# A change to a kernel

A Trainium2 kernel in Tile. Each change is traced through the code before it is run; then its result is given, and at the end why.

## The inputs

From the reference program:

~~~python
D_MODEL = 2048
BATCH = 1
SEQ = 256
DEPTH = 1
DEC_BATCH = 8
DEC_SEQ = 8
PAST_LEN = 2048
PAGE_SIZE = 128
MIX_WIDTH = D_MODEL
LRU_WIDTH = MIX_WIDTH // 2
LRU_BLOCKS = 8
LRU_BLOCK = LRU_WIDTH // LRU_BLOCKS
CONV_WIDTH = 4
LRU_C = 8.0
RWKV_WIDTH = MIX_WIDTH - LRU_WIDTH
RWKV_HEAD = 64
RWKV_HEADS = RWKV_WIDTH // RWKV_HEAD
DECAY_LORA = 64
A_LORA = 64
G_LORA = 160
SHIFT_WIDTH = 3 * RWKV_WIDTH + DECAY_LORA + A_LORA + G_LORA
P_TOTAL = 2 * LRU_WIDTH + SHIFT_WIDTH
RWKV_SPLITS = [RWKV_WIDTH, 2 * RWKV_WIDTH, 3 * RWKV_WIDTH,
               3 * RWKV_WIDTH + DECAY_LORA, 3 * RWKV_WIDTH + DECAY_LORA + A_LORA]
DECAY_SCALE = math.exp(-0.5)
N_MEM = 256
X_HEADS = 4
X_HEAD_DIM = D_MODEL // X_HEADS
D_FF = 4 * D_MODEL
LN_EPS = 1e-5
GN_EPS = 64e-5
ALPHA = (2 * DEPTH) ** 0.25
BETA = (8 * DEPTH) ** -0.25
kernel_name = "hymba_rglru_rwkv7_memxattn_step"
~~~

The reference program's inputs, by name, type and shape:

~~~text
x_prompt: float32 [1, 256, 2048]
x_sample: float32 [8, 8, 2048]
mem_prompt: float32 [1, 256, 2048]
cache_mem_k: float32 [1, 8, 256, 4, 512]
cache_mem_v: float32 [1, 8, 256, 4, 512]
state_lru_h: float32 [1, 8, 1024]
state_lru_conv: float32 [1, 8, 3, 1024]
state_rwkv_S: float32 [1, 8, 16, 64, 64]
state_rwkv_shift: float32 [1, 8, 3360]
w_in: float32 [1, 2048, 5408]
lru_conv_w: float32 [1, 4, 1024]
lru_conv_b: float32 [1, 1024]
lru_wa: float32 [1, 8, 128, 128]
lru_ba: float32 [1, 1024]
lru_wx: float32 [1, 8, 128, 128]
lru_bx: float32 [1, 1024]
lru_L: float32 [1, 1024]
rwkv_mu: float32 [1, 3360]
rwkv_w0: float32 [1, 1024]
rwkv_w_up: float32 [1, 64, 1024]
rwkv_a0: float32 [1, 1024]
rwkv_a_up: float32 [1, 64, 1024]
rwkv_g_up: float32 [1, 160, 1024]
rwkv_k_k: float32 [1, 1024]
rwkv_k_a: float32 [1, 1024]
rwkv_r_k: float32 [1, 16, 64]
rwkv_ln_w: float32 [1, 1024]
rwkv_ln_b: float32 [1, 1024]
w_out: float32 [1, 2048, 2048]
ln1_g: float32 [1, 2048]
ln1_b: float32 [1, 2048]
xa_wq: float32 [1, 2048, 2048]
xa_wk: float32 [1, 2048, 2048]
xa_wv: float32 [1, 2048, 2048]
xa_wo: float32 [1, 2048, 2048]
ln2_g: float32 [1, 2048]
ln2_b: float32 [1, 2048]
mlp_w1: float32 [1, 2048, 8192]
mlp_w2: float32 [1, 8192, 2048]
ln3_g: float32 [1, 2048]
ln3_b: float32 [1, 2048]
~~~

## The kernel

This version passes the check below. Parts that the changes do not touch are left out, as marked.

~~~python
import math
from contextlib import ExitStack
import numpy as np
import concourse.bass as bass
import concourse.tile as tile
from concourse import mybir
F32 = mybir.dt.float32
F32R = mybir.dt.float32r
AF = mybir.ActivationFunctionType
ALU = mybir.AluOpType
AX = mybir.AxisListType
PSUM = bass.MemoryType.PSUM
DRAM = bass.MemoryType.DRAM
D = 2048
NTOK = 320
NP = 256
# ... lines 17 to 20 left out
DECAY = math.exp(-0.5)
# ... lines 22 to 26 left out
WIN_TILES = []
# ... lines 28 to 30 left out
def _groups(n, first):
    g, m = [], 0
    while m < n:
        s = first if m == 0 else 1
        g.append((m, s))
        m += s
    return g
G_IN = _groups(len(WIN_TILES) - 2, 4) + [(len(WIN_TILES) - 2, 2)]
G_SQ = _groups(16, 4)
G_V = [(0, 4), (4, 4), (8, 4), (12, 4)]
# ... lines 41 to 50 stand in the diff
    p = np.arange(128)
    c[:, C_BO:C_BO + 128] = (p[:, None] // 64 == p[None, :] // 64)
    c[:, C_ONE:C_ONE + 128] = 1.0
    t = np.arange(64)
    low = (t[:, None] > t[None, :]).astype(np.float32)
    same = (t[:, None] // 8 == t[None, :] // 8).astype(np.float32)
    up, upi = low.T, low.T + np.eye(64, dtype=np.float32)
# ... lines 58 to 65 stand in the diff
for _name, _w in (("mu", 27), ("w0", 8), ("a0", 8), ("kk", 8), ("ka", 8), ("rk", 8), ("lnw", 8), ("lnb", 8),
                  ("cw0", 8), ("cw1", 8), ("cw2", 8), ("cw3", 8), ("cb", 8), ("ba", 8), ("bx", 8), ("lam", 8),
                  ("g1", 16), ("b1", 16), ("g2", 16), ("b2", 16), ("g3", 16), ("b3", 16),
                  ("h0", 64), ("sh", 216), ("cv", 192)):
    VEC[_name] = _n
    _n += _w
# ... lines 72 to 94 stand in the diff
        n = 1
        for d in out.shape[1:]:
            n *= d
# ... lines 98 to 115 stand in the diff
        end = max(self.free[e], t) + c
        self.free[e] = end
        if self.cur is not None:
            self.cur.t = end + 0.1
    def pick(self, n, costs):
        t = self.clock if self.cur is None else max(self.clock, self.cur.t)
        return min(costs, key=lambda e: max(self.free[e], t) + costs[e][0] + costs[e][1] * n)
    def dma(self, t=2.5):
        if self.cur is not None:
            self.cur.t = max(self.clock, self.cur.t) + t
    def add(self, gen, name=None, after=0.0, eng=None):
        self.tasks.append(Task(gen, name, self.clock + after, eng is None, eng))
    def run(self, gen, name=None):
        task = Task(gen, name, self.clock)
        self.tasks.append(task)
        self.step(task)
# ... lines 132 to 134 left out
        prev, self.cur = self.cur, task
# ... lines 136 to 144 left out
        self.cur = prev
# ... lines 146 to 172 left out
PE = "PE"
# ... lines 174 to 177 left out
        eng, e, sch = self._x
# ... lines 179 to 184 left out
class Stream:
    def __init__(self, nc, sch, A, tt, raw, hp, lp, srcs, ahead_load, ahead_conv):
        self.nc, self.sch, self.A, self.tt = nc, sch, A, tt
# ... lines 188 to 193 left out
        sch.poll = self.poll
# ... lines 195 to 214 left out
        cur, self.sch.cur = self.sch.cur, None
        self.A.copy(h, t)
        self.sch.cur = cur
# ... lines 218 to 220 left out
    def get(self, i):
        while self.n_load < min(len(self.srcs), i + 1 + self.al):
            self.load()
        while self.n_conv < min(self.n_load, i + 1 + min(i, self.ac)):
            self.conv()
        self.poll(i)
        return self.c.pop(i)
def body(ctx, tc, I, O):
    nc = tc.nc
    ctx.enter_context(tc.manual_schedule())
    sch = Sched()
    V, A, G, T = (Eng(e, n, sch) for e, n in ((nc.vector, "V"), (nc.scalar, "A"), (nc.gpsimd, "G"), (nc.tensor, "T")))
    mult, add, sub, mx = ALU.mult, ALU.add, ALU.subtract, ALU.max
    def cols(ap):
        n = 1
# ... lines 236 to 248 stand in the diff
    rawp = ctx.enter_context(tc.tile_pool(name="wraw", bufs=4))
    hp = ctx.enter_context(tc.tile_pool(name="wh", bufs=3))
    lp = ctx.enter_context(tc.tile_pool(name="wl", bufs=3))
    psp = ctx.enter_context(tc.tile_pool(name="ps", bufs=8, space=PSUM))
# ... lines 253 to 267 stand in the diff
        return E[:, DER[name] + i:DER[name] + i + w]
    sh_out = cst.tile([128, 27, 9], F32, name="sh_out")
    cv_out = cst.tile([128, 8, 9, 3], F32, name="cv_out")
    h_out = cst.tile([128, 8, 9], F32, name="h_out")
    srcs = []
    base = {}
    def reg(key, name, i0, n):
        base[key] = len(srcs)
        srcs.extend(I[name][i0 + i] for i in range(n))
# ... lines 277 to 288 left out
    def mm_piece(i, p, g, act, N, ps, after=None):
# ... lines 290 to 304 left out
    def mm_group(first, g, act, N, after=None):
        ps = [ax() for _ in range(g)]
# ... lines 307 to 318 left out
    class Act:
# ... lines 320 to 344 left out
        def put(self, kt, raw):
            h, l = self(kt)
            A.copy(h, raw)
            tt(l, raw, h.bitcast(F32), sub)
# ... lines 349 to 352 left out
    def derive():
        V.tensor_scalar(der("w0h", 0, 8), vec("w0", 0, 8), 0.5, None, op0=mult)
# ... lines 355 to 366 stand in the diff
        A.activation(t0, lam, AF.Abs)
        A.activation(t0, t0, AF.Exp, scale=-1.0)
        yield
        V.tensor_scalar(t1, t0, 2.0, None, op0=add)
        V.reciprocal(t1, t1)
        V.tensor_mul(t0, t0, t1)
        V.tensor_mul(t1, t0, t0)
        V.memset(t2, 1.0 / 17.0)
        for k in range(7, -1, -1):
            V.tensor_mul(t2, t2, t1)
            V.tensor_scalar(t2, t2, 1.0 / (2 * k + 1), None, op0=add)
            if k % 2:
                yield
        V.tensor_mul(t2, t2, t0)
        V.tensor_scalar(t3, lam, -1.0, 0.0, op0=mult, op1=mx)
        V.scalar_tensor_tensor(t3, t2, 2.0, t3, op0=mult, op1=add)
        V.tensor_scalar(der("sp8", 0, 8), t3, LRU_C, None, op0=mult)
        V.tensor_scalar(der("nsp8", 0, 8), t3, -LRU_C, None, op0=mult)
    mk = drp.tile([16, 128, NP], F32, name="mk")
    mv = drp.tile([128, 2, D], F32, name="mv")
    with ExitStack() as mx_ctx:
        tp = mx_ctx.enter_context(tc.tile_pool(name="tmp", bufs=NTMP))
# ... lines 389 to 396 stand in the diff
            nc.sync.dma_start(t, I["x"][kt // 2][:, kt % 2, :])
            if kt % 2 and st.n_load < 4:
# ... lines 399 to 412 stand in the diff
        for kt in range(1, 4):
# ... lines 414 to 420 stand in the diff
        bx = [drp.tile([45 * MS], F32, name=f"bx{i}") for i in range(2)]
        for i in range(2):
            nc.gpsimd.dma_start(bx[i][0:40960].rearrange("(p n) -> p n", p=128), d1)
            nc.gpsimd.dma_start(bx[i][40960:40960 + 5760].rearrange("(p n) -> p n", p=128), d1[:, :45])
        def blocks(t, h):
# ... lines 426 to 466 stand in the diff
            return ap.rearrange("p a s -> p (a s)")
        def loras(p):
            LW[p] = p2.tile([128, 128], F32, name="lw")
# ... lines 470 to 485 stand in the diff
            lw = LW.pop(p)
            k2 = tmp()
            A.activation(k2, zk, AF.Square, scale=vec("kk", p))
            pw, pa = ax(), ax()
# ... lines 490 to 547 stand in the diff
                             MU[:, 0:1].to_broadcast([128, 4, 2, 64]))
            sch.cur.t -= 1.0
# ... lines 550 to 560 stand in the diff
                V.tensor_mul(GM[:, i, 4], p4[i][:, 0:128].rearrange("p (a t) -> p a t", a=2), MU[:, 1])
            inv = {}
            sch.add(invert(p, GM, inv), ("inv", p), 0.5)
# ... lines 564 to 582 stand in the diff
                for h in HS:
                    mm(pv[h, c * 64:c * 64 + 64], zv[h, c * 64:c * 64 + 64], ident[h, h])
            yield
            for i, h in enumerate(HS):
                copy(UV[h, :, i, :], pv[h, :256].rearrange("p (c i) -> p c i", c=4))
            bk_used.add(p)
            lg = p2.tile([128, 2, 128], F32, name="lg")
            nc.sync.dma_start(lg, I["lora"][p, :, 1:3])
            S0 = p2.tile([128, 8, 64], F32, name="S0")
            nc.sync.dma_start(S0, I["S0"][p])
            while "XT" not in inv:
                yield 1.0
            XT = inv["XT"]
            smp = {}
            sch.add(sample(p, S0, AR, XT, GM, B4, UV4, PT, smp), ("smp", p))
            yield PE
            po = ax()
# ... lines 600 to 615 stand in the diff
                for i, o in enumerate(HS[::-1]):
                    copy(UV[o, c, i, :], pr[o, 64:128])
                yield PE
                for i, h in enumerate(HS):
                    mm(pr[h, 128:192], BT[:, c, 64 * i:64 * i + 64], UV[:, c, i, :])
                Sn = p2.tile([128, 64], F32, name="S")
                if c:
# ... lines 623 to 633 stand in the diff
            o = tmp()
            A.copy(o[:, :NP], po[:, :NP])
# ... lines 636 to 665 stand in the diff
            yield
            for h in range(2):
                nc.sync.dma_start(blocks(bm[b], h), GM[HS[1 - h], h, :, 0, :])
            sch.dma()
            Mp = p1.tile([40, 16, 16], F32, name="Mp")
            Xp = p1.tile([40, 16, 16], F32, name="Xp")
            tt = p1.tile([40, 64], F32, name="tt")
            yield
# ... lines 674 to 692 stand in the diff
            sch.dma()
            yield
            Xn = p1.tile([128, 5, 64], F32, name="Xn")
            for h in range(2):
                nc.sync.dma_start(Xn[HS[1 - h]], blocks(bx[b], h))
            sch.dma()
            XT = p2.tile([128, 5, 64], F32, name="XT")
            yield
            V.transpose(XT.rearrange("p c s -> p (c s)"), Xn.rearrange("p c s -> p (c s)"))
            yield PE
            Q = [slice(32 * g, 32 * g + 32) for g in range(4)]
# ... lines 704 to 724 stand in the diff
            for c in range(5):
                for g in (0, 2):
                    mm(pz[Q[g + 1], c * 32:c * 32 + 32], GM[Q[g], 1 - g // 2, c, 0, 32:64], Xn[Q[g], c, 0:32])
            Z = p1.tile([128, 5, 32], F32, name="Z")
            for g in (1, 3):
                copy(Z[Q[g]], pz[Q[g], 0:160].rearrange("p (c s) -> p c s", c=5))
            yield PE
            px = ax()
            for c in range(5):
                for g in (0, 2):
                    mm(px[Q[g], c * 32:c * 32 + 32], Z[Q[g + 1], c, :], XT[Q[g + 1], c, 32:64])
# ... lines 736 to 739 left out
            res["XT"] = XT
        def sample(p, S0, AR, XT, GM, B4, UV, PT, res):
            RO = p1.tile([128, 2, 64], F32, name="RO")
            ro = ax()
            for b in range(8):
                for h in HS:
                    mm(ro[h, b * 16:b * 16 + 16], S0[h, b, :], AR[h, 4, :, b * 8:b * 8 + 8])
            yield
            copy(RO.rearrange("p a (b t) -> p a b t", t=8),
                 ro[:, 0:128].rearrange("p (b a t) -> p a b t", a=2, t=8))
            yield PE
# ... lines 751 to 756 stand in the diff
            yield PE
            for o in HS:
                mm(pr[o, 64:128], XT[o, 4, :], R[o, :])
            for i, o in enumerate(HS[::-1]):
                copy(UV[o, i], pr[o, 64:128])
            yield
            um = [p1.tile([128, 8, 64], F32, name=f"um{i}") for i in range(2)]
            for i in range(2):
                tt(um[i], UV[:, i:i + 1, :].to_broadcast([128, 8, 64]),
                                BM.unsqueeze(2).to_broadcast([128, 8, 64]), mult)
            sch.cur.t -= 2.0
# ... lines 768 to 776 stand in the diff
            pu = ax()
            for i, h in enumerate(HS):
                mm(pu[h, :], B4[:, i, :], um[i].rearrange("p b i -> p (b i)"))
# ... lines 780 to 782 left out
            tt(S0, S0, PT[:, 4:12].unsqueeze(2).to_broadcast([128, 8, 64]), mult)
            nc.gpsimd.dma_start(O["Ss"][p], S0)
        lru = {}
        def lru_load(i):
            if i < 8:
                lru["w", i] = p2.tile([128, 2, 128], F32, name="lruw")
                nc.sync.dma_start(lru["w", i], I["lru_w"][i])
        def lru_task(i, ue):
            lw = lru.pop(("w", i))
# ... lines 792 to 798 stand in the diff
            xc = tmp()
# ... lines 800 to 820 stand in the diff
            A.activation(ta, r, AF.Tanh, scale=der("sp8", i))
            A.activation(r, a, AF.Square)
# ... lines 823 to 829 stand in the diff
            r0 = r[:, NP:NTOK].rearrange("p (b t) -> p b t", t=8)[:, :, 0]
            t8 = p1.tile([128, 8], F32, name="t8")
            tt(t8, a0, vec("h0", 8 * i, 8), mult)
            tt(r0, r0, t8, add)
            G.memset(a0, 0.0)
# ... lines 835 to 842 stand in the diff
            q = r
# ... lines 844 to 853 stand in the diff
        z = {}
        def on_win(m, ps):
            kind, i = WIN_TILES[m]
            if m == 4:
                sch.drain("der")
            if kind == "c":
# ... lines 860 to 871 stand in the diff
                    sch.add(rwkv(i, z.pop(("r", i)), z.pop(("k", i)), z.pop(("v", i))), ("rwkv", i), 2.0)
# ... lines 873 to 879 stand in the diff
                G.memset(ue[:, 0:3], 0.0)
                G.tensor_copy(us[:, :, 0:3], vec("cv", 24 * i, 24).rearrange("p (b t) -> p b t", t=3))
                sch.drain(("lru", i - 1))
                sch.add(lru_task(i, ue), ("lru", i), 1.0)
            else:
                u = tmp()
                A.copy(u, ps[:, :NTOK])
                lru["u", i] = u
        lru_load(0)
        def mem_prod(kt):
            t = tmp(NP)
            nc.sync.dma_start(t, I["mem"][kt // 4][:, kt % 4, :])
            Mm.put(kt, t)
        Mm = Act(U[0:8], NP, prod=mem_prod)
        linear("w_in", G_IN, X, NTOK, on_win, lambda kt: Mm.need(kt) if kt % 4 == 3 and kt < 15 else None)
        def on_k(m, ps):
            t = tmp(NP)
            A.copy(t, ps[:, :NP])
            nc.gpsimd.dma_start(mk[m], t)
# ... lines 899 to 904 stand in the diff
        nc.gpsimd.dma_start(O["shift"], sh_out)
        nc.gpsimd.dma_start(O["conv"], cv_out)
        nc.gpsimd.dma_start(O["lru_h"], h_out)
    def v_group(g, first, pool):
        ps = [ax() for _ in range(2)]
        for p in range(8):
            h, l = st.get(first + p)
# ... lines 912 to 921 left out
            t = pool.tile([128, 2, 256], F32, name=("pr", "prs", "prT", "prTs")[2 * (g % 2) + m])
# ... lines 923 to 926 left out
    class Norm:
        def __init__(self, pool, gname, bname, dt):
# ... lines 929 to 931 left out
            self.cb = pool.tile([128, NTOK], F32, name="cb", bufs=1)
# ... lines 933 to 1032 left out
    RU = [lambda n, i=i: rp.tile([128, 4, n], F32R, tag=f"r{i}", name=f"r{i}") for i in range(8)]
    with ExitStack() as c:
        wp = c.enter_context(tc.tile_pool(name="n1", bufs=2, reuse_waits="tile"))
        sp = c.enter_context(tc.tile_pool(name="soft", bufs=1, reuse_waits="tile"))
# ... lines 1037 to 1119 left out
        def attend_prompt(h, q):
# ... lines 1121 to 1140 left out
            pr = sp.tile([128, 2, 256], F32, name="pr")
# ... lines 1142 to 1149 left out
            pt = ax()
# ... lines 1151 to 1158 left out
            prL = sp.tile([128, 2, 256], F32R, name="pr")
            V.tensor_sub(prL, pt.rearrange("p (m t) -> p m t", m=2), prT.bitcast(F32))
            yield PE
            for d2 in range(2):
                pa = ax()
# ... lines 1164 to 1177 left out
        def attend_sample(h, q):
# ... lines 1179 to 1189 left out
            pr = sp.tile([128, 2, 256], F32, name="prs")
            yield from softmax(ps, pr, "mxs")
            yield PE
            pt = ax()
# ... lines 1194 to 1201 left out
            for g2 in range(2):
                pa = ax()
# ... lines 1204 to 1212 left out
                pt = ax()
# ... lines 1214 to 1260 left out
        ps = [ax() for _ in range(6)]
# ... lines 1262 to 1269 left out
        for _ in n2.finish():
            pass
        X2 = Act(RU)
# ... lines 1273 to 1311 left out
        for _ in n3.finish():
# ... lines 1313 to 1323 left out
def _layout(a):
# ... lines 1325 to 1332 left out
    codes = np.zeros((D, 384), f)
    codes[:, :288] = w[:, base + 3072:]
    tiles = {"x": 0, "g": 1024, "r": base, "k": base + 1024, "v": base + 2048}
    cols = [codes[:, i * 128:i * 128 + 128] if k == "c" else w[:, tiles[k] + i * 128:tiles[k] + i * 128 + 128]
# ... lines 1337 to 1357 left out
    cv = a["cache_mem_v"][0].reshape(8, 2, 128, 4, 512)
    r["cache_v"] = cv.transpose(3, 0, 2, 1, 4)
    mu = np.zeros((27 * 128,), f)
    mu[:3360] = a["rwkv_mu"][0]
    sh = np.zeros((8, 27 * 128), f)
# ... lines 1363 to 1383 left out
def _unlayout(o):
# ... lines 1385 to 1390 left out
    cv = o["conv"].transpose(2, 3, 1, 0).reshape(9, 3, 1024)
    Sp = o["Sp"].reshape(16, 64, 64).transpose(0, 2, 1).reshape(1, 1, 16, 64, 64)
    Ss = o["Ss"].reshape(16, 64, 8, 64).transpose(2, 0, 3, 1).reshape(1, 8, 16, 64, 64)
    sh = o["shift"].transpose(2, 1, 0).reshape(9, 27 * 128)[:, :3360]
    out = (yp, ys, mk, mv, h[None, :1], cv[None, :1], Sp, sh[None, :1], h[None, 1:], cv[None, 1:], Ss, sh[None, 1:])
    return tuple(np.ascontiguousarray(x, dtype=np.float32) for x in out)
def kernel(**inputs):
# ... lines 1398 to 1401 left out
    I = {k: nc.dram_tensor("in_" + k, x.shape, mybir.dt.from_np(x.dtype), kind="ExternalInput").ap()
# ... lines 1403 to 1408 left out
~~~

## The check

Each version is built for the chip and then run in the instruction-level simulator with its race detector on. The run must end, and the outputs must be finite and agree with the reference within bounds. A version can fail by a data race, a semaphore race, a deadlock, NaN or inf, wrong values, a read of memory that it has not written, or a refusal by the build. The simulator fills memory that was never written with NaN and refuses most reads of bytes that still belong to an earlier tile. Tile gives a tile its slot at its first write; tiles of one tag take their slots in the order in which the code first writes them, while other ready work may be reordered; a deadlock over slots is found when the kernel is built.

## Change 1, to the kernel above

~~~diff
--- before.py
+++ after.py
@@ -41,10 +41,12 @@
 G_1 = _groups(16, 1)
 G_WK = _groups(16, 2)
 G_WO = [(0, 4), (4, 2)] + [(m, 1) for m in range(6, 16)]
-C_ID, C_BO, C_ONE, C_SEL, C_MU = 0, 128, 256, 384, 384 + 320
+C_ID, C_ONE, C_SEL, C_BO = 0, 128, 256, 256 + 512
+C_MU = C_BO + 128
 C_BM = C_MU + 256
-C_MB = C_BM + 8
-C_N = C_MB + 64
+C_CEN = C_BM + 8
+C_ODD = C_CEN + 128
+C_N = C_ODD + 1
 def _const_block():
     c = np.zeros((128, C_N), np.float32)
     c[:, C_ID:C_ID + 128] = np.eye(128)
@@ -58,8 +60,11 @@
     mu = np.stack([np.stack([up, upi], 1), np.stack([up * same, upi * same], 1)], 1)
     c[:, C_MU:C_MU + 256] = np.tile(mu.reshape(64, 256), (2, 1))
     c[:, C_BM:C_BM + 8] = (p[:, None] % 64 // 8 == np.arange(8)[None, :])
-    off = (t[:, None] // 32 == t[None, :] // 32) & (t[:, None] // 16 < t[None, :] // 16)
-    c[:, C_MB:C_MB + 64] = np.tile(off, (2, 1))
+    for j in range(4):
+        c[32 * j, C_SEL + 128 * j:C_SEL + 128 * j + 64] = 1.0
+        c[32 * j + 16, C_SEL + 128 * j + 64:C_SEL + 128 * j + 128] = 1.0
+    c[:, C_CEN:C_CEN + 128] = np.eye(128) - c[:, C_BO:C_BO + 128] / 64
+    c[:, C_ODD] = p % 32 >= 16
     return c
 VEC = {}
 _n = 0
@@ -72,23 +77,25 @@
 NVEC = _n
 DER = {}
 _n = 0
-for _name, _w in (("w0h", 8), ("a0h", 8), ("ka2", 8), ("ka1", 8), ("nba", 8), ("bxh", 8), ("sp8", 8), ("nsp8", 8),
-                  ("t0", 8), ("t1", 8), ("t2", 8), ("t3", 8), ("eps", 1), ("geps", 1), ("mdec", 1), ("pdec", 1)):
+for _name, _w in (("w0h", 8), ("a0h", 8), ("ka2", 8), ("ka1", 8), ("kkh", 8), ("sp8", 8), ("nsp8", 8),
+                  ("t0", 8), ("t1", 8), ("t2", 8), ("t3", 8), ("eps", 1), ("geps", 1), ("mdec", 1)):
     DER[_name] = _n
     _n += _w
 NDER = _n
-NTMP = 20
+NTMP = 18
 NPB = 3
 MARGIN = 0.3
 QUEUE = 1.2
 NKV = 8
 TB = 80
+TABLE = {AF.Exp: (0,), AF.Tanh: (0, 2), AF.Sigmoid: (2,), AF.Sqrt: (3,)}
 class Sched:
     def __init__(self):
         self.clock = 0.0
         self.free = {"V": 0.0, "A": 0.0, "G": 0.0}
         self.tasks = []
         self.cur = None
+        self.table = 0
         self.poll = lambda: None
     def account(self, e, op, a, k):
         out = a[0] if a else k["out"]
@@ -98,18 +105,24 @@
         if e == "T":
             m = a[1].shape[-1]
             if a[1].dtype == F32R:
-                c = max(n / 2400.0, 0.107)
+                c = (n + 32) / 2400.0
             else:
-                c = max(m / 128 * 0.214, 4 * n / 2400.0)
-                c *= 0.3 if m <= 32 else 0.75 if m <= 64 else 1.0
+                c = max(m / 128 * 0.107, 4 * n / 2400.0)
+                c *= 0.3 if m <= 32 else 0.55 if m <= 64 else 1.0
             self.clock += c
             if self.cur is not None:
                 self.cur.t = max(self.cur.t, self.clock + 0.2)
             return
         if e == "V":
-            c = 0.06 + 5.5e-3 * n if op == "reciprocal" else 0.12 + 1.06e-3 * n
+            c = (0.06 + 6.5e-3 * n if op == "reciprocal" else 0.12 + 2.3e-3 * n if op == "tensor_tensor_scan" else
+                 0.15 + 1.05e-3 * n)
         elif e == "A":
-            c = 0.22 + 0.75e-3 * n
+            c = 0.2 + 0.85e-3 * n
+            f = TABLE.get(a[2]) if op == "activation" else None
+            if f is not None:
+                if self.table not in f:
+                    self.table = f[0]
+                    c += 1.3
         else:
             c = 0.15 + 2.1e-3 * n
         t = self.clock if self.cur is None else max(self.clock, self.cur.t)
@@ -236,13 +249,14 @@
         for d in ap.shape[1:]:
             n *= d
         return n
+    pool_wait = [6.0]
     def copy(out, in_):
-        if sch.pick(cols(out), {"V": (0.12, 1.06e-3), "A": (0.22, 0.75e-3)}) == "V":
+        if sch.pick(cols(out), {"V": (0.15, 1.05e-3), "A": (0.2, 0.85e-3)}) == "V":
             V.tensor_copy(out, in_)
         else:
             A.copy(out, in_)
     def tt(out, a, b, op):
-        e = sch.pick(cols(out), {"V": (0.12, 1.06e-3), "G": (0.15, 2.1e-3)})
+        e = sch.pick(cols(out), {"V": (0.15, 1.05e-3), "G": (0.15 + pool_wait[0], 2.3e-3)})
         (V if e == "V" else G).tensor_tensor(out, a, b, op=op)
     cst = ctx.enter_context(tc.tile_pool(name="cst", bufs=1))
     up = ctx.enter_context(tc.tile_pool(name="units", bufs=1))
@@ -253,15 +267,11 @@
     drp = ctx.enter_context(tc.tile_pool(name="dr", bufs=1, space=DRAM))
     def ax():
         return psp.tile([128, 512], F32, name="ps")
-    K = cst.tile([128, C_N], F32, name="K")
+    K = cst.tile([128, C_BO], F32, name="K")
     W = cst.tile([128, NVEC], F32, name="W")
     E = cst.tile([128, NDER], F32, name="E")
     ident = K[:, C_ID:C_ID + 128]
-    bones = K[:, C_BO:C_BO + 128]
     ones = K[:, C_ONE:C_ONE + 128]
-    MU = K[:, C_MU:C_MU + 256].rearrange("p (c a t) -> p c a t", c=2, a=2)
-    BM = K[:, C_BM:C_BM + 8]
-    MB = K[:, C_MB:C_MB + 64]
     def vec(name, i, w=1):
         return W[:, VEC[name] + i:VEC[name] + i + w]
     def der(name, i=0, w=1):
@@ -355,12 +365,10 @@
         V.tensor_scalar(der("a0h", 0, 8), vec("a0", 0, 8), 0.5, None, op0=mult)
         V.tensor_scalar(der("ka2", 0, 8), vec("ka", 0, 8), 0.5, None, op0=mult)
         V.tensor_scalar(der("ka1", 0, 8), vec("ka", 0, 8), -0.5, 1.0, op0=mult, op1=add)
-        V.tensor_scalar(der("nba", 0, 8), vec("ba", 0, 8), -1.0, None, op0=mult)
-        V.tensor_scalar(der("bxh", 0, 8), vec("bx", 0, 8), 0.5, None, op0=mult)
+        V.tensor_scalar(der("kkh", 0, 8), vec("kk", 0, 8), -0.5, None, op0=mult)
         V.memset(der("eps"), LN_EPS)
         V.memset(der("geps"), GN_EPS)
         V.memset(der("mdec"), -0.5 * DECAY)
-        V.memset(der("pdec"), 0.5 * DECAY)
         yield
         lam = vec("lam", 0, 8)
         t0, t1, t2, t3 = (der(f"t{i}", 0, 8) for i in range(4))
@@ -389,8 +397,20 @@
         pp = mx_ctx.enter_context(tc.tile_pool(name="pair", bufs=NPB))
         p2 = mx_ctx.enter_context(tc.tile_pool(name="pair2", bufs=2))
         p1 = mx_ctx.enter_context(tc.tile_pool(name="one", bufs=1))
+        KM = p1.tile([128, C_N - C_BO], F32, name="KM")
+        def km_(c, n):
+            return KM[:, c - C_BO:c - C_BO + n]
+        bones, CEN, BM, ODD = km_(C_BO, 128), km_(C_CEN, 128), km_(C_BM, 8), km_(C_ODD, 1)
+        MU = km_(C_MU, 256).rearrange("p (c a t) -> p c a t", c=2, a=2)
+        omu = p1.tile([128, 27], F32, name="omu")
+        shm = p1.tile([128, 27, 8], F32, name="shm")
+        def derive0():
+            mu = vec("mu", 0, 27)
+            V.tensor_scalar(omu, mu, -1.0, 1.0, op0=mult, op1=add)
+            V.tensor_tensor(shm, vec("sh", 0, 216).rearrange("p (j b) -> p j b", b=8),
+                            mu.unsqueeze(2).to_broadcast([128, 27, 8]), op=mult)
         def tmp(n=NTOK):
-            return tp.tile([128, 352], F32, name="t")[:, :n]
+            return tp.tile([128, 356], F32, name="t")[:, :n]
         xr = {}
         def x_tile(kt):
             xr[kt] = t = tmp()
@@ -399,14 +419,15 @@
                 st.load()
             if kt == 7:
                 nc.sync.dma_start(W, I["vecs"])
-                nc.sync.dma_start(K, I["cst"])
+                nc.sync.dma_start(K, I["cst"][:, 0:C_BO])
+                nc.sync.dma_start(KM, I["cst"][:, C_BO:C_N])
         def x_prod(kt):
             while len(xr) < min(kt + 4, KT):
                 x_tile(len(xr))
             X.put(kt, xr[kt])
             if kt == 12:
+                derive0()
                 sch.add(derive(), "der", 1.0)
-                G.tensor_copy(bones_r, bones)
         X = Act(U[0:8], prod=x_prod)
         x_tile(0)
         st.load()
@@ -414,7 +435,9 @@
             x_tile(kt)
         code = p1.tile([128, NTOK], F32, name="code")
         sg = p1.tile([128, 2, NTOK], F32, name="sg")
+        d0 = p1.tile([128, NTOK], F32, name="d0")
         d1 = p1.tile([128, NTOK], F32, name="d1")
+        nc.gpsimd.memset(d0, 0.0)
         nc.gpsimd.memset(d1, 0.0)
         MS = 64 * 16 + 16
         bm = [drp.tile([45 * MS], F32, name=f"bm{i}") for i in range(2)]
@@ -426,41 +449,27 @@
             return bass.AP(tensor=t.tensor, offset=t.offset + 4 * h * MS, ap=[[64, 64], [8 * MS, 5], [1, 64]])
         def diag(t):
             return bass.AP(tensor=t.tensor, offset=t.offset, ap=[[MS, 40], [64, 16], [1, 16]])
+        def seqs(ap):
+            return ap[:, NP:NTOK].rearrange("p (b t) -> p b t", t=8)
         def shifted(j, ps, out):
-            ue = tmp(329)
-            us = ue[:, 257:329].rearrange("p (b t) -> p b t", t=9)
-            A.copy(ue[:, 1:257], ps[:, :NP])
-            A.copy(us[:, :, 1:9], ps[:, NP:NTOK].rearrange("p (b t) -> p b t", t=8))
-            V.memset(ue[:, 0:1], 0.0)
-            V.tensor_copy(us[:, :, 0:1], vec("sh", 8 * j, 8).unsqueeze(2))
-            dd = tmp(329)
-            tt(dd[:, 0:328], ue[:, 0:328], ue[:, 1:329], sub)
-            G.tensor_copy(sh_out[:, j, 0:1], ue[:, 256:257])
-            G.tensor_copy(sh_out[:, j, 1:9], us[:, :, 8:9].rearrange("p b o -> p (b o)"))
-            yield
-            V.scalar_tensor_tensor(out[:, :NP], dd[:, :NP], vec("mu", j), ue[:, 1:257], op0=mult, op1=add)
-            V.scalar_tensor_tensor(out[:, NP:NTOK].rearrange("p (b t) -> p b t", t=8),
-                                   dd[:, 257:329].rearrange("p (b t) -> p b t", t=9)[:, :, 0:8],
-                                   vec("mu", j), us[:, :, 1:9], op0=mult, op1=add)
+            A.activation(out, ps[:, :NTOK], AF.Identity, scale=omu[:, j:j + 1])
+            A.copy(sh_out[:, j, :], ps[:, 255:NTOK:8])
+            V.scalar_tensor_tensor(out[:, 1:NP], ps[:, 0:NP - 1], vec("mu", j), out[:, 1:NP], op0=mult, op1=add)
+            V.scalar_tensor_tensor(seqs(out)[:, :, 1:8], seqs(ps)[:, :, 0:7], vec("mu", j), seqs(out)[:, :, 1:8],
+                                   op0=mult, op1=add)
+            V.tensor_add(out[:, NP:NTOK:8], out[:, NP:NTOK:8], shm[:, j, :])
         def codes(i, ps):
             z = tmp()
-            yield from shifted(24 + i, ps, z)
+            shifted(24 + i, ps, z)
             yield
             if i == 0:
                 A.activation(code[0:64], z[0:64], AF.Tanh)
                 A.copy(code[64:128], z[64:128])
             else:
-                o = sg[:, i - 1, :]
-                A.activation(o, z, AF.Tanh, scale=0.5)
-                yield
-                V.tensor_scalar(o, o, 0.5, 0.5, op0=mult, op1=add)
-        def starts(ap):
-            return [ap[:, 0:NP].rearrange("p (c t) -> p c t", t=64)[:, :, 0],
-                    ap[:, NP:NTOK].rearrange("p (b t) -> p b t", t=8)[:, :, 0]]
+                A.activation(sg[:, i - 1, :], z, AF.Sigmoid)
         def c5(ap):
             return ap.rearrange("p (c t) -> p c t", t=64)
         HS = (slice(0, 64), slice(64, 128))
-        bones_r = p1.tile([128, 128], F32R, name="bones_r")
         LW = {}
         bk_used = set()
         def both(ap):
@@ -470,16 +479,16 @@
             nc.sync.dma_start(LW[p], I["lora"][p, :, 0])
         def mm(o, a, b, start=True, stop=True):
             T.matmul(o, a, b, start=start, stop=stop, skip_group_check=True)
-        def halves(x):
-            hl = [tp.tile([128, 352], F32R, name="t")[:, :NTOK] for _ in range(2)]
-            A.copy(hl[0], x)
-            tt(hl[1], x, hl[0].bitcast(F32), sub)
-            return hl
-        def head_sums(hl):
+        def head_sums(x):
             ps = ax()
-            T.matmul(ps[:, :NTOK], bones_r, hl[0], start=True, stop=False)
-            T.matmul(ps[:, :NTOK], bones_r, hl[1], start=False, stop=True)
-            return ps
+            for j in range(4):
+                mm(ps[32 * j:32 * j + 32, 0:TB], bones[:, 48:80], x[:, TB * j:TB * j + TB])
+            return ps[:, 0:TB]
+        def head_spread(x):
+            ps = ax()
+            for j in range(4):
+                mm(ps[:, TB * j:TB * j + TB], K[:, C_SEL + 128 * j:C_SEL + 128 * j + 128], x)
+            return ps[:, :NTOK]
         def rwkv(p, zr, zk, zv):
             while sch.alive("codes"):
                 yield 0.5
@@ -490,58 +499,59 @@
             T.matmul(pw[:, :NTOK], lw[0:64, :], code[0:64, :], start=True, stop=True)
             T.matmul(pa[:, :NTOK], lw[64:128, :], code[64:128, :], start=True, stop=True)
             yield
-            th, w, wi = tmp(), tmp(), tmp()
+            th, ta = tmp(), tmp()
+            X2 = p1.tile([128, 2, NTOK], F32, name="X2")
             A.activation(th, pw[:, :NTOK], AF.Tanh, scale=0.5, bias=der("w0h", p))
-            A.activation(w, th, AF.Exp, scale=-0.5 * DECAY, bias=der("mdec"))
-            A.activation(wi, th, AF.Exp, scale=0.5 * DECAY, bias=der("pdec"))
-            ta, km = th, tmp()
             A.activation(ta, pa[:, :NTOK], AF.Tanh, scale=0.5, bias=der("a0h", p))
-            A.activation(km, ta, AF.Identity, scale=der("ka2", p), bias=der("ka1", p))
-            for a, b in zip(starts(d1), starts(w)):
-                G.tensor_copy(a, b)
-                G.memset(b, 0.0)
-            yield PE
-            pn = ax()
-            T.matmul(pn[:, :NTOK], bones, k2, start=True, stop=True)
-            yield
-            G.tensor_scalar(ta, ta, -0.5, -0.5, op0=mult, op1=add)
-            V.tensor_mul(km, zk, km)
-            rk = tmp()
-            V.scalar_tensor_tensor(rk, zr, vec("rk", p), km, op0=mult, op1=mult)
-            kk = k2
-            V.tensor_scalar(kk, pn[:, :NTOK], 1e-24, None, op0=mx)
+            A.activation(X2[:, 0], ta, AF.Identity, scale=der("ka2", p), bias=der("ka1", p))
+            yield PE
+            pn = head_sums(k2)
+            for d, t0, t1 in ((d0, 1, None), (d1, 0, 1)):
+                for v, n in ((c5, NP), (seqs, NTOK)):
+                    A.activation(v(d[:, :n])[:, :, t0:t1], v(th[:, :n])[:, :, t0:t1], AF.Exp, scale=-0.5 * DECAY,
+                                 bias=der("mdec"))
+            yield
+            qn = p1.tile([128, TB], F32, name="qn")
+            V.tensor_scalar(qn, pn, 1e-24, None, op0=mx)
+            V.tensor_mul(X2[:, 0], zk, X2[:, 0])
+            A.activation(qn, qn, AF.Sqrt)
+            rk = th
+            V.scalar_tensor_tensor(rk, zr, vec("rk", p), X2[:, 0], op0=mult, op1=mult)
+            P = tmp(1 + NTOK)
+            G.memset(P[:, 0:1], 1.0)
+            V.tensor_tensor_scan(P[:, 1:], d0, d1, 0.0, op0=mult, op1=add)
+            P0, P1 = P[:, :NTOK], P[:, 1:]
+            V.reciprocal(qn, qn)
             yield PE
             pb = ax()
             T.matmul(pb[:, :NTOK], bones, rk, start=True, stop=True)
-            A.activation(kk, kk, AF.Sqrt)
-            yield
-            bv = pp.tile([128, NTOK], F32, name="bv")
-            V.tensor_mul(bv, zv, pb[:, :NTOK])
-            P, Pi = rk, w
-            V.tensor_tensor_scan(P, w, d1, 0.0, op0=mult, op1=add)
-            V.reciprocal(kk, kk)
-            V.scalar_tensor_tensor(kk, zk, vec("kk", p), kk, op0=mult, op1=mult)
-            yield
-            tt(wi, wi, kk, mult)
-            tt(kk, kk, ta, mult)
-            AR = pp.tile([128, 5, 2, 64], F32, name="AR")
+            pq = head_spread(qn)
+            yield
+            kk = k2
+            V.scalar_tensor_tensor(kk, zk, der("kkh", p), pq, op0=mult, op1=mult)
+            V.scalar_tensor_tensor(X2[:, 1], ta, 1.0, kk, op0=add, op1=mult)
             while p and p - 1 not in bk_used:
                 yield 0.5
             BK = p1.tile([128, 5, 2, 64], F32, name="BK")
-            sch.cur.t -= 1.6
-            V.reciprocal(Pi, P)
-            for i, h in enumerate(HS):
-                tt(BK[h, :, 1 - i, :], c5(kk[h]), c5(Pi[h]), mult)
-                tt(BK[h, :, i, :], c5(km[h]), c5(Pi[h]), mult)
-            V.tensor_mul(AR[:, :, 0, :], c5(P), c5(wi))
-            tt(AR[:, :, 1, :], c5(P), c5(zr), mult)
+            Pi = rk
+            V.reciprocal(Pi, P1)
+            V.tensor_tensor(BK.rearrange("p c a t -> p a c t"), X2.rearrange("p a (c t) -> p a c t", t=64),
+                            c5(Pi).unsqueeze(1).to_broadcast([128, 2, 5, 64]), op=mult)
+            AR = pp.tile([128, 5, 2, 64], F32, name="AR")
+            V.scalar_tensor_tensor(AR[:, :, 0, :], c5(P0), -2.0, c5(kk), op0=mult, op1=mult)
+            A.activation(AR[:, 0:4, 0, 0:1], c5(kk)[:, 0:4, 0:1], AF.Copy, scale=-2.0)
+            A.activation(AR[:, 4, 0, 0:64:8], kk[:, NP:NTOK:8], AF.Copy, scale=-2.0)
+            V.tensor_mul(AR[:, :, 1, :], c5(P1), c5(zr))
             GM = pp.tile([128, 2, 5, 2, 64], F32, name="GM")
-            yield PE
-            pg = []
-            for i, h in enumerate(HS):
-                pg.append(ax())
-                for c in range(4):
-                    mm(pg[i][:, c * 128:c * 128 + 128], both(BK[h, c]), AR[h, c, :, :])
+            def slots(i):
+                return (HS[i], 0), (HS[1 - i], 1)
+            yield PE
+            pg = [ax(), ax()]
+            for c in range(4):
+                for s in range(2):
+                    for i, h in enumerate(HS):
+                        o, a = slots(i)[s]
+                        mm(pg[i][o, c * 128:c * 128 + 128], BK[h, c, a, :], AR[h, c, :, :])
             yield
             for i in range(2):
                 V.tensor_mul(GM[:, i, 0:4], pg[i].rearrange("p (c a t) -> p c a t", c=4, a=2),
@@ -550,11 +560,16 @@
             yield PE
             B4 = pp.tile([128, 2, 64], F32, name="B4")
             UV4 = pp.tile([128, 2, 64], F32, name="UV4")
-            p4 = []
+            p4 = [ax(), ax()]
+            for s in range(2):
+                for i, h in enumerate(HS):
+                    o, a = slots(i)[s]
+                    mm(p4[i][o, 0:128], BK[h, 4, a, :], AR[h, 4, :, :])
+            for s in range(2):
+                for i, h in enumerate(HS):
+                    o, a = slots(i)[s]
+                    mm(p4[i][o, 128:192], BK[h, 4, a, :], ident[h, h])
             for i, h in enumerate(HS):
-                p4.append(ax())
-                mm(p4[i][:, 0:128], BK[h, 4, :, :], AR[h, 4, :, :])
-                mm(p4[i][:, 128:192], BK[h, 4, :, :], ident[h, h])
                 mm(p4[i][h, 192:256], zv[h, 256:320], ident[h, h])
             yield
             for i, h in enumerate(HS):
@@ -564,19 +579,25 @@
             for i, h in enumerate(HS):
                 copy(B4[:, i], p4[i][:, 128:192])
                 copy(UV4[h, i], p4[i][h, 192:256])
+            bv = pp.tile([128, NTOK], F32, name="bv")
+            V.tensor_mul(bv, zv, pb[:, :NTOK])
             PT = pp.tile([128, 12], F32, name="PT")
-            G.tensor_copy(PT[:, 0:4], c5(P)[:, 0:4, 63])
-            G.tensor_copy(PT[:, 4:12], P[:, NP:NTOK].rearrange("p (b t) -> p b t", t=8)[:, :, 7])
+            G.tensor_copy(PT[:, 0:4], c5(P1)[:, 0:4, 63])
+            G.tensor_copy(PT[:, 4:12], seqs(P1)[:, :, 7])
             while sch.alive(("rwkv", p - 2)):
                 yield 1.0
             yield PE
             BT = p2.tile([128, 4, 128], F32, name="BT")
             UV = p2.tile([128, 4, 2, 64], F32, name="UV")
-            pt = ax()
+            pt = [ax(), ax()]
             for c in range(4):
-                mm(pt[:, c * 128:c * 128 + 128], both(BK[:, c]), ident)
-            yield
-            copy(BT, pt.rearrange("p (c x) -> p c x", c=4))
+                for s in range(2):
+                    for i, h in enumerate(HS):
+                        o, a = slots(i)[s]
+                        mm(pt[i][o, c * 64:c * 64 + 64], BK[h, c, a, :], ident[h, h])
+            yield
+            for i in range(2):
+                copy(BT[:, :, 64 * i:64 * i + 64], pt[i][:, :256].rearrange("p (c x) -> p c x", c=4))
             yield PE
             pv = ax()
             for c in range(4):
@@ -600,16 +621,16 @@
             S = None
             for c in range(4):
                 pr = ax()
+                if c:
+                    for i, h in enumerate(HS):
+                        mm(pr[HS[1 - i], 0:64], AR[h, c, 0, :], S[h, :], True, False)
                 for i, h in enumerate(HS):
-                    o = HS[1 - i]
-                    if c:
-                        mm(pr[o, 0:64], AR[h, c, 0, :], S[h, :], True, False)
-                    mm(pr[o, 0:64], GM[h, i, c, 0, :], UV[h, c, i, :], not c, True)
+                    mm(pr[HS[1 - i], 0:64], GM[h, i, c, 0, :], UV[h, c, i, :], not c, True)
                 R = p2.tile([128, 64], F32, name="R")
                 copy(R, pr[:, 0:64])
                 if c:
                     ts_ = p2.tile([128, 64], F32, name="ts")
-                    G.tensor_scalar(ts_, S, PT[:, c:c + 1], None, op0=mult)
+                    A.mul(ts_, S, PT[:, c:c + 1])
                 yield PE
                 for o in HS:
                     mm(pr[o, 64:128], XT[o, c, :], R[o, :])
@@ -623,11 +644,11 @@
                     V.scalar_tensor_tensor(Sn, pr[:, 128:192], PT[:, c:c + 1], ts_, op0=mult, op1=add)
                 else:
                     V.tensor_scalar(Sn, pr[:, 128:192], PT[:, 0:1], None, op0=mult)
+                if c:
+                    for h in HS:
+                        mm(po[h, c * 64:c * 64 + 64], S[h, :], AR[h, c, 1, :], True, False)
                 for i, h in enumerate(HS):
-                    q = po[h, c * 64:c * 64 + 64]
-                    if c:
-                        mm(q, S[h, :], AR[h, c, 1, :], True, False)
-                    mm(q, UV[:, c, i, :], GM[:, i, c, 1, :], not c, True)
+                    mm(po[h, c * 64:c * 64 + 64], UV[:, c, i, :], GM[:, i, c, 1, :], not c, True)
                 S = Sn
                 yield PE
             nc.gpsimd.dma_start(O["Sp"][p], S)
@@ -636,30 +657,28 @@
             while "po" not in smp:
                 yield 1.0
             A.copy(o[:, NP:NTOK], smp["po"][:, 0:64])
-            yield
-            o2 = halves(o)
-            yield PE
-            pmn = head_sums(o2)
-            yield
-            V.scalar_tensor_tensor(o, pmn[:, :NTOK], -1.0 / 64, o, op0=mult, op1=add)
+            yield PE
+            pc = ax()
+            T.matmul(pc[:, :NTOK], CEN, o, start=True, stop=True)
             yield
             q = tmp()
-            A.activation(q, o, AF.Square)
-            q2 = halves(q)
-            yield PE
-            pvr = head_sums(q2)
-            yield
-            A.activation(q, pvr[:, :NTOK], AF.Sqrt, scale=1.0 / 64, bias=der("geps"))
-            yield
-            V.reciprocal(q, q)
-            yield
-            tt(o, o, q, mult)
-            G.tensor_scalar(o, o, vec("lnw", p), vec("lnb", p), op0=mult, op1=add)
-            tt(o, o, bv, add)
-            yield PE
+            A.activation(q, pc[:, :NTOK], AF.Square)
+            A.copy(o, pc[:, :NTOK])
+            yield PE
+            pvr = head_sums(q)
+            yield
+            qn = p1.tile([128, TB], F32, name="qg")
+            A.activation(qn, pvr, AF.Sqrt, scale=1.0 / 64, bias=der("geps"))
+            yield
+            V.reciprocal(qn, qn)
+            yield PE
+            pq = head_spread(qn)
             pg = ax()
             T.matmul(pg[:, :NTOK], lg[:, 0, :], sg[:, 0, :], start=True, stop=False)
             T.matmul(pg[:, :NTOK], lg[:, 1, :], sg[:, 1, :], start=False, stop=True)
+            yield
+            V.scalar_tensor_tensor(o, o, vec("lnw", p), pq, op0=mult, op1=mult)
+            V.scalar_tensor_tensor(o, o, vec("lnb", p), bv, op0=add, op1=add)
             V.tensor_mul(yt(8 + p), o, pg[:, :NTOK])
         def invert(p, GM, res):
             b = p % 2
@@ -674,19 +693,15 @@
             nc.sync.dma_start(Mp, diag(bm[b]))
             Mp = Mp.rearrange("p c r -> p r c")
             sch.dma()
-            Mb = p1.tile([128, 5, 64], F32, name="Mb")
-            for h in range(2):
-                o = HS[1 - h]
-                G.tensor_tensor(Mb[o], GM[o, h, :, 0, :], MB[o, None, :].to_broadcast([64, 5, 64]), op=mult)
             nc.gpsimd.memset(Xp, 0.0)
             nc.gpsimd.memset(Xp.rearrange("p t s -> p (t s)")[:, 0:256:17], 1.0)
             yield
             for j in range(15):
                 r, w = 15 - j, j + 1
                 o = tt[:, :r * w].rearrange("p (r w) -> p r w", w=w)
-                V.tensor_tensor(o, Mp[:, j + 1:, j:j + 1].to_broadcast([40, r, w]),
+                G.tensor_tensor(o, Mp[:, j + 1:, j:j + 1].to_broadcast([40, r, w]),
                                 Xp[:, j:j + 1, 0:w].to_broadcast([40, r, w]), op=mult)
-                V.tensor_tensor(Xp[:, j + 1:, 0:w], Xp[:, j + 1:, 0:w], o, op=add)
+                G.tensor_tensor(Xp[:, j + 1:, 0:w], Xp[:, j + 1:, 0:w], o, op=add)
                 if j % 5 == 4:
                     yield
             nc.sync.dma_start(diag(bx[b]), Xp)
@@ -704,21 +719,20 @@
             pz = ax()
             for c in range(5):
                 for g in range(4):
-                    k = 32 * (g % 2)
-                    mm(pz[Q[g], c * 32:c * 32 + 32], Mb[Q[g], c, k:k + 32], Xn[Q[g], c, k:k + 32])
+                    k, q = 32 * (g % 2), slice(32 * g, 32 * g + 16)
+                    mm(pz[Q[g], c * 16:c * 16 + 16], GM[q, 1 - g // 2, c, 0, k:k + 32], Xn[q, c, k:k + 16])
             Z = p1.tile([128, 5, 32], F32, name="Z")
-            copy(Z, pz[:, 0:160].rearrange("p (c s) -> p c s", c=5))
+            A.mul(Z[:, :, 0:16], pz[:, 0:80].rearrange("p (c s) -> p c s", c=5), ODD)
             yield PE
             px = ax()
             for c in range(5):
                 for g in range(4):
                     k = 32 * (g % 2)
-                    mm(px[Q[g], c * 32:c * 32 + 32], Z[Q[g], c, :], XT[Q[g], c, k:k + 32])
+                    mm(px[32 * g:32 * g + 16, c * 16:c * 16 + 16], Z[Q[g], c, 0:16], XT[Q[g], c, k + 16:k + 32])
             yield
             for g in range(4):
-                k = 32 * (g % 2)
-                V.tensor_add(XT[Q[g], :, k:k + 32], XT[Q[g], :, k:k + 32],
-                             px[Q[g], 0:160].rearrange("p (c s) -> p c s", c=5))
+                k, q = 32 * (g % 2), slice(32 * g, 32 * g + 16)
+                copy(XT[q, :, k + 16:k + 32], px[q, 0:80].rearrange("p (c s) -> p c s", c=5))
             V.transpose(Xn.rearrange("p c s -> p (c s)"), XT.rearrange("p c s -> p (c s)"))
             yield PE
             pz = ax()
@@ -751,6 +765,7 @@
             pr = ax()
             for i, h in enumerate(HS):
                 mm(pr[HS[1 - i], 0:64], RO[h, 0, :], ident[h, h], True, False)
+            for i, h in enumerate(HS):
                 mm(pr[HS[1 - i], 0:64], GM[h, i, 4, 0, :], UV[h, i, :], False, True)
             R = p1.tile([128, 64], F32, name="R4")
             copy(R, pr[:, 0:64])
@@ -768,9 +783,9 @@
             yield PE
             po = ax()
             for i, h in enumerate(HS):
-                o = po[h, 0:64]
-                mm(o, UV[:, i, :], GM[:, i, 4, 1, :], True, False)
-                mm(o, ident[h, h], RO[h, 1, :], False, True)
+                mm(po[h, 0:64], UV[:, i, :], GM[:, i, 4, 1, :], True, False)
+            for h in HS:
+                mm(po[h, 0:64], ident[h, h], RO[h, 1, :], False, True)
             res["po"] = po
             yield 1.5
             yield PE
@@ -792,7 +807,7 @@
             us = ue[:, 259:347].rearrange("p (b t) -> p b t", t=11)
             cx = tmp(347)
             cv = cx[:, 0:344]
-            G.tensor_scalar(cv, ue[:, 0:344], vec("cw0", i), vec("cb", i), op0=mult, op1=add)
+            A.activation(cv, ue[:, 0:344], AF.Identity, scale=vec("cw0", i), bias=vec("cb", i))
             yield
             V.scalar_tensor_tensor(cv, ue[:, 1:345], vec("cw1", i), cv, op0=mult, op1=add)
             V.scalar_tensor_tensor(cv, ue[:, 2:346], vec("cw2", i), cv, op0=mult, op1=add)
@@ -800,21 +815,18 @@
             V.scalar_tensor_tensor(xc[:, :NP], ue[:, 3:259], vec("cw3", i), cx[:, :NP], op0=mult, op1=add)
             V.scalar_tensor_tensor(xc[:, NP:NTOK].rearrange("p (b t) -> p b t", t=8), us[:, :, 3:11], vec("cw3", i),
                                    cx[:, 259:347].rearrange("p (b t) -> p b t", t=11)[:, :, 0:8], op0=mult, op1=add)
-            nc.gpsimd.tensor_copy(cv_out[:, i, 0, :], ue[:, 256:259])
-            nc.gpsimd.tensor_copy(cv_out[:, i, 1:9, :], us[:, :, 8:11])
+            A.copy(cv_out[:, i, :, :], ue[:, 256:355].rearrange("p (b t) -> p b t", t=11)[:, :, 0:3])
             yield PE
             pa, px = ax(), ax()
             T.matmul(pa[:, :NTOK], lw[:, 0, :], xc, start=True, stop=True)
             T.matmul(px[:, :NTOK], lw[:, 1, :], xc, start=True, stop=True)
             yield
             r, ti = tmp(), tmp()
-            A.activation(r, pa[:, :NTOK], AF.Exp, scale=-1.0, bias=der("nba", i))
-            A.activation(ti, px[:, :NTOK], AF.Tanh, scale=0.5, bias=der("bxh", i))
+            A.activation(r, pa[:, :NTOK], AF.Sigmoid, bias=vec("ba", i))
+            A.activation(ti, px[:, :NTOK], AF.Sigmoid, bias=vec("bx", i))
             lru_load(i + 1)
             yield
-            V.tensor_scalar(r, r, 1.0, None, op0=add)
-            V.reciprocal(r, r)
-            V.scalar_tensor_tensor(ti, ti, 1.0, xc, op0=add, op1=mult)
+            V.tensor_mul(ti, ti, xc)
             yield
             a, ta = tmp(), tmp()
             A.activation(a, r, AF.Exp, scale=der("nsp8", i))
@@ -823,7 +835,7 @@
             yield
             V.scalar_tensor_tensor(r, r, 1.0, ta, op0=add, op1=mult)
             yield
-            A.activation(r, r, AF.Sqrt, scale=0.25)
+            A.activation(r, r, AF.Sqrt)
             yield
             tt(r, r, ti, mult)
             a0 = a[:, NP:NTOK].rearrange("p (b t) -> p b t", t=8)[:, :, 0]
@@ -835,8 +847,7 @@
             yield
             h = ta
             V.tensor_tensor_scan(h, a, r, 0.0, op0=mult, op1=add)
-            nc.gpsimd.tensor_copy(h_out[:, i, 0:1], h[:, 255:256])
-            nc.gpsimd.tensor_copy(h_out[:, i, 1:9], h[:, NP:NTOK].rearrange("p (b t) -> p b t", t=8)[:, :, 7])
+            A.copy(h_out[:, i, :], h[:, 255:NTOK:8])
             while ("u", i) not in lru:
                 yield 1.0
             u = lru.pop(("u", i))
@@ -844,10 +855,9 @@
             yield
             A.activation(q, u, AF.Square)
             yield
-            G.tensor_scalar(q, q, 0.044715, 1.0, op0=mult, op1=add)
-            tt(q, q, u, mult)
-            yield
-            A.activation(q, q, AF.Tanh, scale=math.sqrt(2.0 / math.pi))
+            V.scalar_tensor_tensor(q, q, 1.0 / 0.044715, u, op0=add, op1=mult)
+            yield
+            A.activation(q, q, AF.Tanh, scale=0.044715 * math.sqrt(2.0 / math.pi))
             yield
             V.scalar_tensor_tensor(q, q, 1.0, u, op0=add, op1=mult)
             V.scalar_tensor_tensor(yt(i), q, 0.5, h, op0=mult, op1=mult)
@@ -860,12 +870,7 @@
                 sch.run(codes(i, ps), "codes")
             elif kind in "rkv":
                 t = tmp()
-                g = shifted({"r": 0, "k": 8, "v": 16}[kind] + i, ps, t)
-                if m < 4:
-                    sch.run(g, "codes")
-                else:
-                    for _ in g:
-                        pass
+                shifted({"r": 0, "k": 8, "v": 16}[kind] + i, ps, t)
                 z[kind, i] = t
                 if kind == "v":
                     sch.drain(("rwkv", i - NPB))
@@ -873,7 +878,7 @@
                 elif kind == "r":
                     loras(i)
             elif kind == "x":
-                ue = tmp(347)
+                ue = tmp(355)
                 us = ue[:, 259:347].rearrange("p (b t) -> p b t", t=11)
                 A.copy(ue[:, 3:259], ps[:, :NP])
                 A.copy(us[:, :, 3:11], ps[:, NP:NTOK].rearrange("p (b t) -> p b t", t=8))
@@ -899,6 +904,7 @@
             nc.gpsimd.dma_start(O["mem_k"][m], t)
         linear("wk", G_WK, Mm, NP, on_k)
         sch.drain()
+        pool_wait[0] = 0.0
         nc.gpsimd.memset(K[:, C_SEL:C_SEL + 512], 0.0)
         for j in range(4):
             nc.gpsimd.memset(K[32 * j:32 * j + 1, C_SEL + 128 * j:C_SEL + 128 * j + 128], 1.0)
~~~

### Trace

1. Hunks in order.
- Constants: C_SEL moves to 256 and is 512 wide, C_BO = 768, C_MU = 896, C_BM = 1152, C_CEN = 1160, C_ODD = 1288, C_N = 1289. The selectors are filled on the host, and MB goes.
- DER loses nba, bxh and pdec and gains kkh. NTMP goes from 20 to 18.
- Sched costs and `pool_wait` change, which shifts engine choice and task order.
- K shrinks to 768 columns. KM, omu, shm and d0 are new in pool `one`.
- `shifted` becomes a plain function reading `ps`.
- `head_sums` and `head_spread` use 80 columns per 32-partition strip.
- rwkv: X2, qn and qg (one buffer each), the scan on d0/d1, BK slot order, matmul orders, and a later read of `pb`.
- invert: 16-wide products masked by ODD, with the recurrence on G.
- sample: order of matmuls.
- lru and GELU: Sigmoid, strided copies, scale folding.

2. Constants. The last KM column is 1288, so its width is 521 and the DMA `I["cst"][:, C_BO:C_N]` matches. `c[:, C_CEN...]` reads the C_BO block, which is set earlier. The late `memset(K[:, C_SEL:C_SEL+512])` covers 256..767, inside K. omu and shm are written in `derive0()` at kt == 12, after the kt == 7 loads and before the first `on_win`, so both have a writer.

3. Space. Pool `one` gains KM 2084, omu 108, shm 864, d0 1280, X2 2560, qn 320 and qg 320 bytes; it loses bones_r 512 and Mb 1280, a net of +5744. `tmp` goes from 20·352·4 = 28160 to 18·356·4 = 25632, and K loses 1056. Net growth is about 2.1 KB. The full total cannot be formed from the printed lines.

4. `shifted`. The slice 255:320:8 gives 255, 263, ..., 319: nine columns for `sh_out[:, j, :]`. Column 0 of out stays (1-mu)·ps, so its predecessor is zero. Columns 1..255 add mu·ps[t-1]. Each sample start (256, 264, ..., 312) gains mu·sh, and the others gain mu·ps of the neighbour. This equals the old blend. Each V instruction has only one PSUM tensor input.

5. Head sums. Do 32-row strips contain both heads? `bones[:, 48:80]` has 16 columns of head 0 and 16 of head 1, so rows 32j..+15 hold head 0's sums and 32j+16..+31 head 1's. The selector rows 32j and 32j+16 spread exactly those to partitions 0..63 and 64..127 for block j. All 128 rows of `qn` are written, so the zero selector entries meet finite data. In the sums, start=True clears one bank × quadrant, and each j has its own quadrant. In the spread, every group is a single matmul in its own columns; by the Trainium skill's PSUM page only bits are cleared, not data.

6. Decay scan. d0 is zeroed, then written only at t ≥ 1 of each chunk or sample; d1 only at t = 0. The scan therefore restarts with w at every start. `P[:, 0:1]` is 1, so P0 is the shifted product. At starts P0 holds the previous chunk's end, but the two AF.Copy writes replace AR there: chunks 0..3 at column 0, chunk 4 at 0:64:8 from kk[256:320:8]. kk is -0.5 times the normalised key, -2·kk restores it, and (tanh+1)·kk is minus a times the key, as before. BK is [km, key], and `slots` sends km to HS[i] and the key to HS[1-i]: the old arrangement.

7. Row tiles. pg[0], p4[0] and pt[0] receive only operands from partitions 0..63; index 1 only 64..127. So no bank of these pairs is written from two row tiles. `pr` does receive both rows, i = 0 into 64..127 and i = 1 into 0..63: disjoint quadrants. Opening both groups before accumulating is safe, because the second start clears only its own quadrants. `po` and the sample follow the same split.

8. d0/d1, X2 and the waits. d0 and d1 are shared, written one yield before the scan; another rwkv at the same stage would overwrite them. Each index adds one rwkv after its own r, k and v tiles, so starts are many matmuls apart. X2 is more exposed: it has one buffer and is written before `while p and p - 1 not in bk_used`, yet read after it. Could rwkv(p+1) write X2 while rwkv(p) waits there? `sch.drain(("rwkv", i - NPB))` ends rwkv(p-2) before rwkv(p+1) is added, so rwkv(p-1) can pass its `alive` test and soon reach `bk_used.add`. rwkv(p) would normally be past BK long before. The scheduler's choice lines are left out, so the order is not proved; a slot cycle remains possible, not shown.

9. PSUM slots. `pb` is now read after p4 rather than one yield later, so one of eight banks is held across the gate. `pt` and the tail's pq/pg each hold two. Removed holds include the second accumulate pair of the old head sums. Whether eight are ever all held depends on the same unseen order.

10. `tmp`. rwkv formerly held k2, th, w, wi, km and rk; now k2, th, ta and P. `shifted` no longer takes two, and `halves` is gone. Eighteen slots against fewer users raises no new shortage.

11. invert. pz[t, j] sums GM[s, t]·Xn[s, j] over the first 16 rows; ODD zeroes t < 16. px has M = 16, starting at 32g, and gives X21 transposed. It lands in XT columns k+16..k+31, which were zero because bx is zero off the 16-blocks; so `copy` replaces the former add. Only Z[:, :, 0:16] is read. Each g stays in its own row and output quadrant. `A.mul` with a [128,1] operand is new, and the Trainium skill states that scale may be a per-partition pointer.

12. Tail and lru. CEN subtracts the head mean; the variance uses scale 1/64. `ue[:, 256:355]` in elevens, first three, reaches column 346 at most, and columns 347 up are never read. h 255:320:8 gives nine. Sigmoid removes the factor of two that `scale=0.25` undid. GELU factors 0.044715 out exactly.

13. Weighing. Values, masks, shapes and quadrants agree with the old kernel. The riskiest new access is X2's single slot across the bk_used gate, together with the longer life of `pb`; `sch.drain(("rwkv", i - NPB))` limits the first without proving it. The forecast is a pass, with a slot deadlock as the main alternative.

Verdict before the run: it passes the check (chance of passing: 69 in 100).

### Result

The version passed the check. It also gave the right result on a Trainium2 chip.

## Why change 1 passed

A near version failed with a data race:

~~~text
PsumBankConflict: PSUM bank conflict (core 0): PE WRITE(ps_1066) and the earlier PE WRITE(ps_1066) both use PSUM bank 5, partitions 64-95, and nothing orders them: the earlier instruction is PE instruction #533 and engine PE is only synchronized with PE instructions through #473. PSUM collision: two Tensor Engine matmuls from different row tiles (stationary operands at SBUF partitions 64 and 0, tiling mode 64x64) write the same PSUM bank quadrant (partitions 64-127 and 64-127) without ordering. The PE array runs different row tiles of one tiling mode concurrently; on trn2 this is NRT error 1004 (PSUM_COLLISION) at 4 or more fp32 columns per matmul and silently wrong sums at 1-2 columns.
[cut]
~~~

From that version to this one:

~~~diff
--- before.py
+++ after.py
@@ -590,12 +590,13 @@
             BT = p2.tile([128, 4, 128], F32, name="BT")
             UV = p2.tile([128, 4, 2, 64], F32, name="UV")
-            pt = ax()
+            pt = [ax(), ax()]
             for c in range(4):
                 for s in range(2):
                     for i, h in enumerate(HS):
                         o, a = slots(i)[s]
-                        mm(pt[o, c * 128 + 64 * i:c * 128 + 64 * i + 64], BK[h, c, a, :], ident[h, h])
-            yield
-            copy(BT, pt.rearrange("p (c x) -> p c x", c=4))
+                        mm(pt[i][o, c * 64:c * 64 + 64], BK[h, c, a, :], ident[h, h])
+            yield
+            for i in range(2):
+                copy(BT[:, :, 64 * i:64 * i + 64], pt[i][:, :256].rearrange("p (c x) -> p c x", c=4))
             yield PE
             pv = ax()
~~~

The likeliest break was the block transpose of BK. For i = 0, h is partitions 0-63; for i = 1, 64-127. With s = 0 the outputs stay in o = h, and with s = 1 they cross. So partitions 64-127 of a bank would receive i = 1 at s = 0 (operand at 64), then i = 0 at s = 1 (operand at 0), with no wait between them.

The near version did that with one `pt = ax()`: the message names stationary operands at 64 and 0, tiling mode 64x64 and one bank quadrant. The passing version writes `pt = [ax(), ax()]` and `mm(pt[i][o, ...` so each bank takes operands from one row tile, as `pg` and `p4` already do.

The rule comes from the PSUM skill page and the message, which agree: different row tiles of one tiling mode must not write one bank and quadrant unordered, and TensorE issue order does not suffice.

`pr` does get both row tiles in one quadrant: `pr[HS[1 - i], 0:64]` from h, then `pr[o, 64:128]` from o. There `copy(R, pr[:, 0:64])` lies between, and the second matmul reads R.

The trace in hindsight. Step 7 decided it, closing `pg`, `p4` and `pt`. Its "disjoint quadrants" is false for `pr` as a whole: 64-127 later gets `XT[o, c, :]` from row 64, ordered through R. Its "`po` and the sample follow the same split" is false for `po`: `po[h]` takes S[h] uncrossed, then all 128 rows of `UV[:, c, i, :]`.

Step 9, "Removed holds include the second accumulate pair", is false: the old `head_sums` put both matmuls in one `ax()`. The tail went from three allocations (pmn, pvr, pg) to four (pc, pvr, pq, pg).

Step 8's "so" names the wrong drain: rwkv(p-1) tests `sch.alive` for rwkv(p-3), which was drained before rwkv(p) was added. Steps 8 and 9 rested on left-out scheduler lines; the build settles their slot-cycle doubts, and step 3's space doubt, for this version.

To carry over. When small matmuls are regrouped, list for each PSUM bank and quadrant the operands' start partitions and tiling modes; where two row tiles of one tiling mode meet, require separate banks or quadrants, operands from one row tile, or an ordering between the two, such as a data dependence through a reader of the first result.
